# A change to a kernel

A Trainium2 kernel in raw Bass for eight cores. Each change is traced through the code before it is run; then its result is given, and at the end why.

## The inputs

From the reference program:

~~~python
D_MODEL = 2048
BATCH = 4
SEQ = 2048
DEPTH = 2
D_MIX = D_MODEL
D_BRANCH = D_MIX // 4
RWKV_HEAD = 64
RWKV_HEADS = D_BRANCH // RWKV_HEAD
RWKV_LORA_W = 64
RWKV_LORA_A = 64
RWKV_GN_EPS = 64e-5
ATT_HEAD = 64
ATT_Q_HEADS = D_BRANCH // ATT_HEAD
ATT_KV_HEADS = 2
ATT_GROUP = ATT_Q_HEADS // ATT_KV_HEADS
WINDOW = 128
ATT_BLOCK = WINDOW
NEG_INF = -1e30
POOL_WINDOWS = (2, 4, 8, 16)
POOL_GROUPS = len(POOL_WINDOWS)
POOL_CH = D_BRANCH // POOL_GROUPS
SGU_CHUNK = 128
SGU_GROUPS = 4
SGU_CH = D_BRANCH // SGU_GROUPS
LN_EPS = 1e-5
NORM_EPS = 1e-6
A_COLS = 3 * D_BRANCH + RWKV_LORA_W + RWKV_LORA_A
B_COLS = D_BRANCH + 2 * ATT_KV_HEADS * ATT_HEAD
C_COLS = D_BRANCH
D_COLS = 2 * D_BRANCH
G_COLS = D_MIX
D_IN = A_COLS + B_COLS + C_COLS + D_COLS + G_COLS
SPLITS = (A_COLS, A_COLS + B_COLS, A_COLS + B_COLS + C_COLS, A_COLS + B_COLS + C_COLS + D_COLS)
def setup_inputs(seed: int = 0) -> dict:
    key = jax.random.key(seed)
    ks = jax.random.split(key, 24)
    L = DEPTH
    nrm = lambda k, shape, s: jax.random.normal(k, shape, jnp.float32) * s
    return {
        'x': nrm(ks[0], (BATCH, SEQ, D_MODEL), 1.0),
        'pre_norm_w': 1.0 + nrm(ks[1], (L, D_MODEL), 0.02),
        'post_norm_w': 1.0 + nrm(ks[2], (L, D_MODEL), 0.02),
        'w_in': nrm(ks[3], (L, D_MODEL, D_IN), D_MODEL ** -0.5),
        'shift_mu': jax.random.uniform(ks[4], (L, A_COLS), jnp.float32),
        'rwkv_w0': jax.random.uniform(ks[5], (L, D_BRANCH), jnp.float32, -4.0, 1.0),
        'rwkv_w_up': nrm(ks[6], (L, RWKV_LORA_W, D_BRANCH), 0.1),
        'rwkv_a0': nrm(ks[7], (L, D_BRANCH), 0.1),
        'rwkv_a_up': nrm(ks[8], (L, RWKV_LORA_A, D_BRANCH), 0.1),
        'rwkv_k_k': 0.85 + nrm(ks[9], (L, D_BRANCH), 0.02),
        'rwkv_k_a': 1.0 + nrm(ks[10], (L, D_BRANCH), 0.02),
        'rwkv_r_k': nrm(ks[11], (L, RWKV_HEADS, RWKV_HEAD), 0.1),
        'rwkv_ln_w': 1.0 + nrm(ks[12], (L, D_BRANCH), 0.02),
        'rwkv_ln_b': nrm(ks[13], (L, D_BRANCH), 0.02),
        'attn_sinks': nrm(ks[14], (L, ATT_Q_HEADS), 0.5),
        'pool_w': nrm(ks[15], (L, POOL_GROUPS, POOL_CH, POOL_CH), POOL_CH ** -0.5),
        'pool_scale': 1.0 + nrm(ks[16], (L, D_BRANCH), 0.02),
        'sgu_norm_w': 1.0 + nrm(ks[17], (L, D_BRANCH), 0.02),
        'sgu_w': nrm(ks[18], (L, SGU_GROUPS, SGU_CHUNK, SGU_CHUNK), 0.5 * SGU_CHUNK ** -0.5),
        'sgu_b': 1.0 + nrm(ks[19], (L, SGU_GROUPS, SGU_CHUNK), 0.02),
        'w_out': nrm(ks[20], (L, D_MIX, D_MODEL), D_MIX ** -0.5),
    }
~~~

## The kernel

This version passes the check below. Parts that the changes do not touch are left out, as marked.

~~~python
import contextlib
import numpy as np
import ml_dtypes
import concourse.bass as bass
import concourse.mybir as mybir
from concourse.bass_utils import run_bass_kernel_spmd
F32 = mybir.dt.float32
BF16 = mybir.dt.bfloat16
AF = mybir.ActivationFunctionType
ALU = mybir.AluOpType
AX = mybir.AxisListType
D = 2048
SEQ = 2048
TB = 512
C0 = -0.6065306597126334
GN_EPS = 64e-5
LN_EPS = 1e-5
NORM_EPS = 1e-6
L = 2
NEG = -1e30
UNITS = [("F", 0, 0), ("F", 1, 0), ("F", 2, 0), ("S", 0, 1), ("F", 3, 0), ("S", 1, 1), ("R", 2, 1), ("R", 3, 1)]
NU = len(UNITS)
ROWS = {0: (0, 1024), 1: (1024, 2048)}
def lay(u):
    return UNITS[u][2]
def full(u):
    return UNITS[u][0] != "S"
def unit(kinds, block, layer):
    return [u for u in range(NU) if UNITS[u][0] in kinds and UNITS[u][1:] == (block, layer)][0]
def beside_light(u):
# ... lines 31 to 36 stand in the diff
            return v
    return -1
NT = 72
# ... lines 40 to 63 left out
    GCOLS["O%d" % _i] = (256 * _i, 256)
GNAMES = list(GCOLS)
for _i in range(5):
# ... lines 67 to 73 stand in the diff
def window(w):
    s = [[] for _ in range(NT)]
    small = [[] for _ in range(NT)]
    def put(t, u, *stage):
        if ok(u) and (full(u) or stage[0] not in FULL_ONLY):
            (s if stage[0] in CHAIN else small)[t].append((stage[0], u) + stage[1:])
# ... lines 80 to 98 left out
    for p, u, t in ((2, w, 2), (3, w, 11), (0, w + 1, 48), (1, w + 1, 56)):
        put(t + (1 if w < 0 and p == 0 else 2 * (p == 0)), u, "lora", p)
        for i, at in enumerate((3, 4) if w >= 0 else (0, 0) if p else (1, 1)):
            put(t + at, u, "pa", p, i)
        for i, at in enumerate((5, 6, 7)):
            put(t + at, u, "pb", p, i)
        put(t + 8 + 2 * (w < 0 and p == 0), u, "pc", p)
    put(49 if w >= 0 else 48, w + 1, "lo")
# ... lines 107 to 125 stand in the diff
    elif light:
        pre = ((20, 23, 24, 25), (20, 24, 26, 27), (25 + gat, 28, 29, 30), (27 + gat, 30, 31, 32))
    else:
        pre = ((33, 36, 37, 38), (35, 38, 41, 42), (39 + 2 * gat, 41 + 2 * gat, 42 + 2 * gat, 43 + 2 * gat), (42 + gat, 44 + gat, 45 + gat, 46 + gat))
    for i, (a, b, c, d) in enumerate(pre):
        put(a, w + 1, "ldn", i)
        put(b, w + 1, "n1", i)
        put(c, w + 1, "n2", i)
# ... lines 134 to 156 left out
def dense(w):
    back, light = ok(w - 1) and full(w - 1), ok(w) and not full(w)
    gat = ok(w + 1) and UNITS[w + 1][0] == "R"
    r = lambda t: t if back else 0
    d = [(w, "A2a", 2, 0, 5), (w, "A2b", 1, 0, 9), (w - 1, "GA1", 2, 3, 5), (w, "A3a", 2, 10, 14), (w, "A3b", 1, 10, 18)]
    if w < NU:
        d += [(w - 1, "O%d" % i, 2, 6, 39 if light else 25) for i in range(8)]
    else:
# ... lines 165 to 172 stand in the diff
    return [x for x in d if ok(x[0])]
def parts(u, g, c):
    if full(u):
# ... lines 176 to 291 left out
    def put(name, v):
        cb[:, slice(*CB[name])] = v
# ... lines 294 to 330 left out
        self.sem = stack.enter_context(nc.semaphore("s_" + name))
        self.n = 0
        self.at = {}
    def hit(self, *step):
        self.n += self.by
        self.at[step] = self.n
        return self.sem, self.by
    def mark(self, *step):
        self.at[step] = self.n
# ... lines 340 to 343 left out
    def wait_ge(self, sig, *step):
        n = sig.at.get(step, 0)
        if n > self.past.get(sig.name, 0):
            self.e.wait_ge(sig.sem, n)
            self.past[sig.name] = n
# ... lines 349 to 357 left out
def build():
    nc = bass.Bass("TRN2", target_bir_lowering=False)
    stack = contextlib.ExitStack()
    def din(name, shape, dt=F32):
        return nc.dram_tensor(name, list(shape), dt, kind="ExternalInput").ap()
    x_d = din("x", [SEQ, D])
# ... lines 364 to 366 left out
    postw_d = din("post_norm_w", [L, D])
# ... lines 368 to 381 left out
    out_d = nc.dram_tensor("out", [1024, D], F32, kind="ExternalOutput").ap()
    wsc = nc.dram_tensor("wsc", [L, len(GNAMES), 128, 16 * 256], BF16).ap()
    xs_d = [nc.dram_tensor("xs%d" % i, [1024, D], F32).ap() for i in range(2)]
    def sb(name, shape, dt=F32, stk=stack):
        return stk.enter_context(nc.sbuf_tensor("s_" + name, list(shape), dt))
    hT = [sb("hT%d" % i, [128, 16, TB], BF16) for i in range(2)]
    yT = sb("yT", [128, 16, TB], BF16)
    wbuf = [sb("wbuf%d" % i, [128, 16 * 256], BF16) for i in range(NW)]
# ... lines 390 to 396 stand in the diff
    nhalf = sb("nhalf", [128, 8])
    sk = sb("sk", [128, L * 8])
# ... lines 399 to 409 left out
    pw = sb("pw", [128, D])
    nsm = sb("nsm", [128, 8, 4])
# ... lines 412 to 419 left out
    bv = [sb("bv%d" % p, [128, TB], BF16) for p in range(4)]
# ... lines 421 to 426 left out
    LR = [sb("LR%d" % i, [128, 2, 2, 256], BF16) for i in range(2)]
# ... lines 428 to 448 left out
    with contextlib.ExitStack() as st:
        xt = [sb("xt%d" % i, [128, D], F32, st) for i in range(2)]
    tr, tk_, tv, tw, tcs, tav, te = [sb("t_" + n, [128, TB]) for n in ("r", "k", "v", "w", "cs", "av", "e")]
    rkp = sb("rkp", [128, TB], BF16)
    sq = sb("sq", [128, TB], BF16)
# ... lines 454 to 470 left out
    S0, S1, S2, PA, PB = PS[0:5]
    PR = PS[5:8]
# ... lines 473 to 481 stand in the diff
    def pc(u, off, n=1):
        l = lay(u)
        return pcol[:, l * NPC + off: l * NPC + off + n]
    def dc(u, off, n=1):
        l = lay(u)
        return dcol[:, l * NDC + off: l * NDC + off + n]
    SIGS = []
    def sig(name, by=1):
        s = Sig(nc, stack, name, by)
        SIGS.append(s)
        return s
    p_ch, a_ch, v_ch = sig("pe_chunk"), sig("act_chunk"), sig("dve_chunk")
    p_ln, a_ln, v_ln, g_ln = sig("pe_lane"), sig("act_lane"), sig("dve_lane"), sig("pool_lane")
    p_pr, a_pr, v_pr = sig("pe_prep"), sig("act_prep"), sig("dve_prep")
    p_at, a_at, v_at, g_at = sig("pe_att"), sig("act_att"), sig("dve_att"), sig("pool_att")
    p_nm, a_nm, v_nm, g_nm = sig("pe_norm"), sig("act_norm"), sig("dve_norm"), sig("pool_norm")
    p_pl, a_pl, v_pl, g_pl = sig("pe_pool"), sig("act_pool"), sig("dve_pool"), sig("pool_pool")
    p_sg, v_sg, g_sg = sig("pe_sgu"), sig("dve_sgu"), sig("pool_sgu")
    v_set, g_set = sig("dve_set"), sig("pool_set")
    d_cb, d_cst, d_wl, d_stg = sig("dma_bf16_const", 16), sig("dma_const", 16), sig("dma_lora", 16), sig("dma_stage", 16)
# ... lines 502 to 513 stand in the diff
    def wait_bank(q, *user):
        if LASTUSE[user] is None:
            return
# ... lines 517 to 522 stand in the diff
        elif k == "LW":
            q.wait_ge(a_pr, *a, "sgw")
        elif k == "LA":
            q.wait_ge(a_pr, *a, "av")
        elif k == "SS":
            q.wait_ge(v_pr, *a, "bmax")
        elif k == "BO":
            q.wait_ge(v_pr, *a, "bv")
# ... lines 531 to 538 left out
        elif k == "NT":
            q.wait_ge(a_nm, *a, "hT")
        elif k == "bd":
            q.wait_ge(a_pl, *a, "pd")
        elif k == "pm":
            q.wait_ge(v_pl, *a, "y")
        elif k == "sg":
            q.wait_ge(v_sg, *a, "s")
# ... lines 547 to 555 stand in the diff
        W = GCOLS[g][1]
        wt = wbuf[j % NW][:, 0:16 * W].rearrange("p (k n) -> p k n", k=16)
        if part == 0:
            q.wait_ge(d_cast[j % NW], j)
            q.wait_ge(d_w[j % NW], j)
            if g[0] in "OP":
                q.wait_ge(v_ch, u, "GA1", 1)
# ... lines 563 to 565 left out
        P = bank("ch", u, g, c)
# ... lines 567 to 580 left out
        elif g[0] in "OPCV":
            src = yT if g[0] in "OP" else h
# ... lines 583 to 618 left out
    def pe_lane(q, kind, u, g, k=0):
# ... lines 620 to 626 left out
        if kind == "ltrb":
            q.wait_ge(v_pr, u, pr[1], "B")
            for e_, P in ((0, PA), (1, PB)):
# ... lines 630 to 634 left out
                rows = slice(e_ * 64, (e_ + 1) * 64)
# ... lines 636 to 728 left out
    def pe_att(q, kind, u, i, g=0, e_=0):
# ... lines 730 to 732 left out
        if kind == "S":
# ... lines 734 to 742 left out
            P = bank("S", u, i, g, e_)
# ... lines 744 to 757 left out
        elif kind == "T":
            q.wait_ge(a_at, u, i, g, 1, "x")
            wait_bank(q, "T", u, i, g)
            P = bank("T", u, i, g)[:, :].bitcast(BF16)
# ... lines 762 to 767 left out
        elif kind == "V":
# ... lines 769 to 771 left out
            P = bank("V", u, i)
# ... lines 773 to 783 left out
        elif kind == "OT":
            q.wait_ge(v_at, u, i, "ot")
            wait_bank(q, "OT", u, i)
            P = bank("OT", u, i)[:, :].bitcast(BF16)
# ... lines 788 to 790 left out
    def pe_norm(q, u, i):
        q.wait_ge(v_nm, u, i, "xn")
        xb = xin(u, i).bitcast(BF16)
        for h in range(2):
            wait_bank(q, "NT", u, i, h)
            P = bank("NT", u, i, h)[:, :].bitcast(BF16)
# ... lines 797 to 800 left out
    def pe_pool(q, kind, u, g):
        e, l = q.e, lay(u)
        if kind == "bd":
            q.wait_ge(a_ch, u, "C1", 1)
            wait_bank(q, "bd", u, g)
            P = bank("bd", u, g)
# ... lines 807 to 863 left out
    def act_chunk(q, u, g, c):
        e, par = q.e, u % 2
        P = bank("ch", u, g, c)
# ... lines 867 to 877 left out
        elif g[0] == "A" or (g, c) == ("X0", 0):
            ci, dst = shift_of(g, c)
# ... lines 880 to 901 left out
        elif g[0] == "C":
            q.wait_ge(v_nm, before(u), 1, "o3")
            h0 = int(g[1]) * 256
            e.copy(out=ztok[:, 2 * c:2 * c + 2, h0:h0 + 256], in_=P[:, :].rearrange("p (a n) -> p a n", a=2)).then_inc(*a_ch.hit(u, g, c))
        elif g[0] == "V":
            q.wait_ge(v_nm, before(u), 3, "o3")
            h0 = int(g[1]) * 256
            e.activation(out=vraw[:, 2 * c:2 * c + 2, h0:h0 + 256], in_=P[:, :].rearrange("p (a n) -> p a n", a=2), func=AF.Gelu).then_inc(*a_ch.hit(u, g, c))
        elif g[0] == "U":
            q.wait_ge(v_nm, before(u), 3, "o3")
            e.activation(out=ug[2 * int(g[1]) + c][:, :], in_=P[:, :], func=AF.Gelu).then_inc(*a_ch.hit(u, g, c))
        elif g[0] == "G":
            n = GN[u, g, c]
# ... lines 915 to 927 stand in the diff
        e = q.e
        if kind == "lo":
            q.wait_ge(v_ch, u, "X0", 0)
            q.wait_ge(p_pr, u - 1, 3, "w")
            e.activation(out=lora_t[0:64, :], in_=tr[0:64, :], func=AF.Tanh).then_inc(*a_pr.hit(u, "lora"))
# ... lines 933 to 961 left out
    def act_lane(q, kind, u, g, k=0):
# ... lines 963 to 980 left out
    def act_att(q, kind, u, i, g=0, e_=0):
        e = q.e
        alone = first(u) and i == 0
        if kind == "S":
            P = bank("S", u, i, g, e_)
# ... lines 986 to 989 left out
            for cc in range(2):
                h = 4 * g + 2 * cc + e_
                c0 = 128 if alone else 0
                ins = e.activation(out=Pt[e_][:, cc, c0:256], in_=P[:, cc * 256 + c0:(cc + 1) * 256], func=AF.Exp, bias=nm[i % 2][:, h:h + 1],
                                   accum_out=sm[i % 2][:, h:h + 1])
# ... lines 995 to 1007 left out
        elif kind == "OT":
            q.wait_ge(p_at, u, i, "OT")
            wait_yT(q, u)
            e.copy(out=yT[:, 4:8, i * 128:(i + 1) * 128], in_=bank("OT", u, i)[:, :].bitcast(BF16)[:, 0:512].rearrange("p (c t) -> p c t", c=4))\
                .then_inc(*a_at.hit(u, i, "y"))
    def act_norm(q, kind, u, i):
# ... lines 1014 to 1031 stand in the diff
            else:
                junk = hT[u % 2][:, :, i * 128:(i + 1) * 128]
            e.activation(out=junk, in_=src.rearrange("p (k t) -> p k t", k=16), func=AF.Square, scale=float(D) ** -0.5,
                         accum_out=nsm[:, n, 0:1]).then_inc(*a_nm.hit(u, i, kind))
        elif kind == "n3":
            for h in range(2):
                q.wait_ge(p_nm, u, i, h)
                q.wait_ge(a_nm, u, i, "n1")
# ... lines 1040 to 1082 left out
    def dve_chunk(q, u, g, c):
        e, l = q.e, lay(u)
        P = bank("ch", u, g, c)
# ... lines 1086 to 1089 left out
        elif g[0] == "A" or (g, c) == ("X0", 0):
            ci, dst = shift_of(g, c)
            out = dst
            q.wait_ge(a_ch, u, g, c)
# ... lines 1094 to 1097 left out
            mu0 = dc(u, MUF + ci) if u and full(u) and not full(before(u, layer=True)) else pc(u, MU + ci)
            e.scalar_tensor_tensor(out=out[:, 0:1], in0=carry[:, l, ci:ci + 1], scalar=mu0, in1=dst[:, 0:1], op0=ALU.mult, op1=ALU.add)\
                .then_inc(*v_ch.hit(u, g, c, "c0"))
# ... lines 1101 to 1106 stand in the diff
            k = "ABCD".index(g[1]) * 4 + h
            q.wait_ge(a_ch, u, g, c)
            if g[1] == "A":
                q.wait_ge(v_ln, (u, 3 + 4 * int(g[2])), "yt")
                wait_yT(q, u)
                e.scalar_tensor_tensor(out=yT[:, k, :], in0=bv[h][:, :], scalar=pc(u, LNB + h), in1=sgt[n % 2][:, :], op0=ALU.add, op1=ALU.mult)\
                    .then_inc(*v_ch.hit(u, g, c))
# ... lines 1114 to 1121 left out
    def dve_prep(q, kind, u, p=0, half=0):
        e = q.e
        if kind == "lo":
            q.wait_ge(v_ch, u, "X0", 0)
            q.wait_ge(p_pr, u - 1, 3, "a")
            e.tensor_copy(out=lora_t[64:128, :], in_=tr[64:128, :]).then_inc(*v_pr.hit(u, "lora"))
            return
        pp = prevP(u, p)
        if kind == "pa" and half == 0:
            q.wait_ge(a_pr, u, p, "sgw")
# ... lines 1132 to 1138 stand in the diff
            e.tensor_tensor(out=te[:, :].rearrange("p (c t) -> p c t", c=4), in0=tcs[:, :].rearrange("p (c t) -> p c t", c=4),
                            in1=tcs[:, 63:512:128].unsqueeze(2).to_broadcast([128, 4, 128]), op=ALU.subtract).then_inc(*v_pr.hit(u, p, "cc"))
            q.wait_ge(v_pr, u, p, "cc")
            e.scalar_tensor_tensor(out=tw[:, :], in0=te[:, :], scalar=-1.0, in1=tw[:, :], op0=ALU.add, op1=ALU.subtract).then_inc(*v_pr.hit(u, p, "pw"))
            q.wait_ge(a_pr, u, p, "rho")
            q.wait_ge(v_ln, (u - 1, 4 * (p // 2) + 2), "H")
            e.tensor_tensor(out=srho[:, p, 0:3], in0=sC[:, p, 0:3], in1=rho[:, p, 1:4], op=ALU.mult).then_inc(*v_pr.hit(u, p, "srho"))
# ... lines 1146 to 1183 left out
    def dve_lane(q, kind, u, g, k=0):
# ... lines 1185 to 1191 left out
        if kind == "ltrb":
            q.wait_ge(v_pr, u, pr[1], "beta")
            q.wait_ge(p_ln, prevG(*M), "Y")
            for e_, P in ((0, PA), (1, PB)):
                q.wait_ge(p_ln, G, "ltrb", e_)
                for pi in range(2):
                    ins = e.scalar_tensor_tensor(out=LR[b][:, e_, pi, 0:nt], in0=P[:, pi * 256:pi * 256 + nt], scalar=beta[:, pr[pi], ch, e_:e_ + 1], in1=m2,
# ... lines 1199 to 1210 left out
        elif kind == "hb":
# ... lines 1212 to 1215 left out
            for pi in range(2):
                if u and full(u) and not full(before(u, layer=True)):
                    ins = e.tensor_scalar(out=Hb[b][:, pi, :], in0=Hc[:, l, pr[pi], :], scalar1=rho[:, pr[pi], 0:1], scalar2=flag[:, 0:1], op0=ALU.mult, op1=ALU.mult)
                else:
                    ins = e.tensor_scalar(out=Hb[b][:, pi, :], in0=Hc[:, l, pr[pi], :], scalar1=rho[:, pr[pi], 0:1], scalar2=None, op0=ALU.mult)
# ... lines 1221 to 1232 left out
        elif kind == "post":
# ... lines 1234 to 1237 left out
            for pi in range(2):
                p = pr[pi]
                src = S2[:, 256 + pi * 128:256 + (pi + 1) * 128]
                if ch < 3:
                    ins = e.scalar_tensor_tensor(out=Hb[1 - b][:, pi, :], in0=src, scalar=srho[:, p, ch:ch + 1], in1=C_("bd"), op0=ALU.mult, op1=ALU.mult)
                else:
                    ins = e.scalar_tensor_tensor(out=Hc[:, l, p, :], in0=src, scalar=sC[:, p, 3:4], in1=C_("bd"), op0=ALU.mult, op1=ALU.mult)
            ins.then_inc(*v_ln.hit(G, "H"))
        elif kind == "gn1":
# ... lines 1247 to 1249 left out
            for hh in range(4):
                ins = e.bn_stats(out=st6[:, hh, :], in_=PB[:, hh * 64:(hh + 1) * 64])
            ins.then_inc(*v_ln.hit(G, "st"))
            q.wait_ge(v_ln, G, "st")
            for hh in range(4):
                ins = e.bn_aggr(out=mv[:, hh, :], in_=st6[:, hh, :])
# ... lines 1256 to 1259 left out
        elif kind == "gn2":
# ... lines 1261 to 1263 left out
            for hh in range(4):
                ins = e.tensor_scalar(out=yh[:, hh * 64:(hh + 1) * 64], in0=PB[:, hh * 64:(hh + 1) * 64], scalar1=mv[:, hh, 0:1], scalar2=grs[:, hh:hh + 1],
                                      op0=ALU.subtract, op1=ALU.mult)
            ins.then_inc(*v_ln.hit(G, "yn"))
        elif kind == "yt":
            q.wait_ge(p_ln, G, "yt")
            q.wait_ge(v_pr, u, pr[1], "bv")
            for pi in range(2):
                p = pr[pi]
                ins = e.scalar_tensor_tensor(out=bv[p][:, csl], in0=PA[:, :].bitcast(BF16)[:, pi * 128:(pi + 1) * 128], scalar=pc(u, LNW + p), in1=bv[p][:, csl],
                                             op0=ALU.mult, op1=ALU.add)
            ins.then_inc(*v_ln.hit(G, "yt"))
    def dve_att(q, kind, u, i, g=0, e_=0):
        e, l = q.e, lay(u)
        alone = first(u) and i == 0
        n_, s_ = nm[i % 2], sm[i % 2]
# ... lines 1280 to 1288 left out
        elif kind == "V":
            q.wait_ge(v_at, u, i, 1, 1, "nm")
            q.wait_ge(v_at, *((u, i - 1, "den") if i else (before(u), 3, "den")))
            e.tensor_tensor(out=es[:, :], in0=sk[:, l * 8:l * 8 + 8], in1=n_[:, :], op=ALU.add).then_inc(*v_at.hit(u, i, "sa"))
            q.wait_ge(a_at, u, i, "es")
            e.tensor_tensor(out=den[:, :], in0=s_[:, :], in1=es[:, :], op=ALU.add).then_inc(*v_at.hit(u, i, "den"))
            q.wait_ge(v_at, u, i, "den")
            e.reciprocal(out=den[:, :], in_=den[:, :]).then_inc(*v_at.hit(u, i, "rden"))
            q.wait_ge(v_at, u, i, "rden")
            q.wait_ge(p_at, u, i, "V")
            q.wait_ge(p_at, *((u, i - 1, "OT") if i else (before(u), 3, "OT")))
# ... lines 1300 to 1311 stand in the diff
            q.wait_ge(g_nm, u, i, "n1")
            q.wait_ge(d_pw, u, "pre")
            q.wait_ge(a_nm, u, i, "n1")
            e.scalar_tensor_tensor(out=xin(u, i).bitcast(BF16)[:, 0:D], in0=xin(u, i), scalar=nsm[:, i, 3:4], in1=pw[:, :], op0=ALU.mult, op1=ALU.mult)\
                .then_inc(*v_nm.hit(u, i, "xn"))
        elif kind == "o2":
            q.wait_ge(g_nm, u, i, "o1")
            q.wait_ge(d_pw, u, "post")
            e.scalar_tensor_tensor(out=o[:, i, :], in0=o[:, i, :], scalar=nsm[:, 4 + i, 3:4], in1=pw[:, :], op0=ALU.mult, op1=ALU.mult)\
# ... lines 1321 to 1329 stand in the diff
        q.wait_ge(g_set, "state")
        for st in STAGES:
# ... lines 1332 to 1342 left out
                dve_prep(q, kind, *a)
            elif kind in ("ltrb", "akrk", "tk", "hb", "sv", "post", "gn1", "gn2", "yt"):
# ... lines 1345 to 1351 stand in the diff
                q.wait_ge(p_pl, u, g, "pm")
                wait_yT(q, u)
                e.tensor_scalar(out=yT[:, 8 + g, :], in0=bank("pm", u, g)[:, :], scalar1=pc(u, PSC + g), scalar2=None, op0=ALU.mult).then_inc(*v_pl.hit(u, g, "y"))
            elif kind == "dn" and a[2] == 0:
                u, i = a[:2]
                q.wait_ge(a_ch, u, "V1", i // 2)
                q.wait_ge(v_sg, *((u, i - 1, "mv") if i else (before(u), 3, "vn")))
                e.bn_stats(out=dst6[:, :], in_=vraw[:, i, :]).then_inc(*v_sg.hit(u, i, "st"))
# ... lines 1360 to 1376 left out
                e.scalar_tensor_tensor(out=sT[:, :].rearrange("p (i t) -> p i t", i=4), in0=bank("sg", u, g)[:, :].rearrange("p (i t) -> p i t", i=4),
                                       scalar=pc(u, SNW + g), in1=brep[:, g:g + 1, :].to_broadcast([128, 4, 128]), op0=ALU.mult, op1=ALU.add)\
# ... lines 1379 to 1383 left out
    def pool_cast(q, j):
# ... lines 1385 to 1390 left out
        if j >= NW:
            q.wait_ge(p_ch, *JL[j - NW], LASTC[JL[j - NW]])
            q.wait_ge(d_scr[j % NW], j - NW)
        c0, W = GCOLS[g]
        src = (wout_d if g[0] == "O" else win_d)[l, :, 16 * c0:16 * (c0 + W)]
        q.e.dma_start(out=wbuf[j % NW][:, 0:16 * W], in_=src).then_inc(*d_cast[j % NW].hit(j))
    def pool_prog(q):
        e = q.e
# ... lines 1399 to 1405 stand in the diff
            kind, a = st[0], st[1:]
            if kind == "ch":
# ... lines 1408 to 1410 left out
            elif kind in ("n1", "o1"):
                u, i = a
                n = i if kind == "n1" else 4 + i
                q.wait_ge(v_nm, u, i, kind)
# ... lines 1415 to 1425 stand in the diff
                q.wait_ge(v_ln, G, "ve")
                q.wait_ge(v_ln, M if M[0] < 0 or full(M[0]) else (before(G[0]), 7), "yn")
                e.tensor_tensor(out=grs[:, :], in0=gve[:, :], in1=nhalf[:, 0:4], op=ALU.pow).then_inc(*g_ln.hit(G, "rs"))
            elif kind == "dn" and a[2] == 0:
                u, i = a[:2]
                q.wait_ge(v_sg, u, i, "ve")
                q.wait_ge(v_sg, before(u), i, "vn")
                e.tensor_tensor(out=drs[:, i:i + 1], in0=dve_[:, i:i + 1], in1=nhalf[:, 0:1], op=ALU.pow).then_inc(*g_sg.hit(u, i))
# ... lines 1434 to 1438 left out
                e.tensor_copy(out=kprev[:, l, :, :], in_=kcur[u % 2][:, :, 384:512]).then_inc(*g_at.hit(u, "kp"))
            elif kind == "zp":
                u, l = a[0], lay(a[0])
                q.wait_ge(p_pl, u, 3, "bd")
                q.wait_ge(a_ch, u, "C1", 1)
                e.tensor_copy(out=zprev[:, l, :], in_=ztok[:, 3, :]).then_inc(*g_pl.hit(u, "zp"))
            elif kind == "o3" and a[0] == NU - 1:
                store_tile(q, *a)
            elif kind in ("ldo", "ldn"):
                u, i = a
                if UNITS[u][0] == "R":
# ... lines 1450 to 1459 stand in the diff
        u, g = JL[j]
        l = lay(u)
# ... lines 1462 to 1464 left out
        W = GCOLS[g][1]
        q.wait_ge(p_ch, *JL[j - NW], LASTC[JL[j - NW]])
        q.wait_ge(d_scr[j % NW], j - NW)
        q.wait_ge(d_scr[f % NW], f)
        q.e.dma_start(out=wbuf[j % NW][:, 0:16 * W], in_=wsc[l, GNAMES.index(weights(g)), :, 0:16 * W]).then_inc(*d_w[j % NW].hit(j))
# ... lines 1470 to 1509 stand in the diff
                d_cst.mark("all")
                e.dma_start(out=pw[:], in_=prew_d[0:1, :].partition_broadcast(128)).then_inc(*d_pw.hit(0, "pre"))
# ... lines 1512 to 1523 left out
        e.dma_start(out=triu[:], in_=tril_d[:, :]).then_inc(*d_stg.hit())
        d_stg.mark("all")
# ... lines 1526 to 1532 stand in the diff
        for st in STAGES:
            kind, a = st[0], st[1:]
            if kind == "ch":
                u, g, c = a
                l, j = lay(u), J[u, g]
                if j == 0 and c == FIRSTC[u, g]:
                    sp_stage(q)
                if c == FIRSTC[u, g] and KEPT[l, weights(g)] == j:
                    W = GCOLS[g][1]
                    q.wait_ge(d_cast[j % NW], j)
                    e.dma_start(out=wsc[l, GNAMES.index(g), :, 0:16 * W], in_=wbuf[j % NW][:, 0:16 * W]).then_inc(*d_scr[j % NW].hit(j))
                if c == LASTC[u, g]:
                    sp_load(q, j + NW)
# ... lines 1546 to 1560 stand in the diff
                    b = UNITS[u][1]
# ... lines 1562 to 1570 stand in the diff
                u, l = a[0], lay(a[0])
                q.wait_ge(v_sg, before(u), 3, "s")
                e.dma_start(out=brep[:].rearrange("p g i -> p (g i)"), in_=sgub_d[l:l + 1, :].partition_broadcast(128)).then_inc(*d_br.hit(u))
# ... lines 1574 to 1576 left out
                elif not full(before(u, layer=True)):
                    q.wait_ge(v_nm, before(u), 3, "o3")
                    q.wait_ge(v_sg, before(u), 3, "y")
# ... lines 1580 to 1587 stand in the diff
        prog(Queue(Dry()))
    for s in SIGS:
        s.n = 0
# ... lines 1591 to 1657 left out
~~~

## The check

Each version is built for the chip and then run in the instruction-level simulator with its race detector on. The run must end, and the outputs must be finite and agree with the reference within bounds. A version can fail by a data race, a semaphore race, a deadlock, NaN or inf, wrong values, a read of memory that it has not written, or a refusal by the build. The simulator fills memory that was never written with NaN and refuses most reads of bytes that still belong to an earlier tile.

## Change 1, to the kernel above

~~~diff
--- before.py
+++ after.py
@@ -31,6 +31,8 @@
     return u >= 0 and u + 1 < NU and not full(u + 1)
 def first(u):
     return u == 0
+def folded(u):
+    return u >= 0 and full(u) and not beside_light(u)
 def before(u, par=False, layer=False):
     for v in range(u - 1, -1, -1):
         if (lay(v) == lay(u)) if layer else (full(v) and (not par or (u - v) % 2 == 0)):
@@ -67,7 +69,7 @@
     GCOLS["P%d" % _i] = GCOLS["O%d" % _i]
 def weights(g):
     return "O" + g[1] if g[0] == "P" else g
-FULL_ONLY = ("gn1", "gn2", "yt", "ldo", "o1", "o2", "o3", "S", "T", "V", "OT", "kp", "bd", "pm", "dn", "sg", "zp")
+FULL_ONLY = ("gn1", "gn2", "yt", "ldo", "ldp", "o1", "o2", "os", "o3", "S", "T", "V", "OT", "kp", "bd", "pm", "dn", "sg", "zp")
 CHAIN = ("hb", "z0", "sv", "post")
 def ok(u):
     return 0 <= u < NU
@@ -107,19 +109,28 @@
     back, light = ok(w - 1) and full(w - 1), ok(w) and not full(w)
     gat = ok(w - 1) and UNITS[w - 1][0] == "R"
     if w == NU:
-        post = ((None, 14, 15, 16), (None, 16, 17, 18), (None, 27, 28, 29), (None, 28, 29, 30))
+        post = ((None, 14), (None, 15), (None, 27), (None, 28))
     elif light:
         post = ((33, 40, 41, 42), (33, 42, 43, 44), (44, 44, 45, 46), (46, 46, 47, 48))
     else:
-        post = ((20, 26, 27, 28), (20, 28, 29, 30), (29 + 2 * gat, 30, 31, 32 + gat), (31 + 2 * gat, 32, 33, 34 + gat))
-    for i, (a, b, c, d) in enumerate(post):
+        post = ((20, 27), (20, 28), (25, 29 + gat), (25, 30 + gat))
+    for i, at in enumerate(post):
         if w < NU:
-            put(a, w - 1, "ldo", i)
+            put(at[0], w - 1, "ldo", i)
         if w == NU - 1:
             put(36 + i, w, "ldo", i)
-        put(b, w - 1, "o1", i)
-        put(c, w - 1, "o2", i)
-        put(d, w - 1, "o3", i)
+        if folded(w - 1):
+            if w == NU and i in (0, 2):
+                put(at[1] - 1, w - 1, "os", i, i + 2)
+            elif w < NU and i == 0:
+                put(26, w - 1, "os", 0, 4)
+            put(at[1], w - 1, "o3", i)
+        elif back:
+            put(at[1], w - 1, "o1", i)
+            put(at[2], w - 1, "o2", i)
+            put(at[3], w - 1, "o3", i)
+    if ok(w) and folded(w):
+        put(36 if w == NU - 1 else 66, w, "ldp")
     gat = ok(w + 1) and UNITS[w + 1][0] == "R"
     if w < 0:
         pre = ((33, 34, 35, 37), (33, 36, 37, 39), (33, 38, 39, 41), (33, 40, 41, 43))
@@ -165,8 +176,8 @@
         d += [(w - 1, "O%d" % i, (0,), 6, 12) for i in range(8)]
         d += [(w - 1, g, (1,), 13, 25) for g in ("O5", "O6", "O7", "P0", "P1", "P2", "P3", "P4")]
     d += [(w, "X1", 2, 0, 25)] * first(w)
-    d += [(w, "Q0", 2, r(26), 29), (w, "Q1", 2, r(26), 30), (w, "C0", 2, r(31), 34), (w, "C1", 2, r(31), 35), (w, "V0", 2, r(35), 40), (w, "V1", 2, r(35), 42),
-          (w, "U0", 2, r(35), 47), (w, "U1", 2, r(35), 49)]
+    d += [(w, "Q0", 2, r(26), 29), (w, "Q1", 2, r(26), 30), (w, "C0", 2, r(29), 34), (w, "C1", 2, r(29), 35), (w, "V0", 2, r(31), 40), (w, "V1", 2, r(31), 42),
+          (w, "U0", 2, r(31), 47), (w, "U1", 2, r(31), 49)]
     d += [(w + 1, "X0", 2, 33 if light else 47 + gat, 48), (w + 1, "A0a", 2, 50, 52), (w + 1, "A0b", 1, 50, 55), (w + 1, "A1a", 2, 57 if w < 0 else 56, 60), (w + 1, "A1b", 1, 57 if w < 0 else 56, 63)]
     d += [(w, "GA0", 2, 39, 71), (w, "GC0", 2, 45, 71), (w, "GC1", 2, 45, 71), (w + 1, "X1", 2, 33 if light else 48, 71)][:4 if w >= 0 else 3]
     d += [(w, g, 2, 57, 71) for g in ("GD0", "GD1")] + [(w, g, 2, 66, 71) for g in ("GB0", "GB1")]
@@ -390,7 +401,8 @@
     cb = sb("cb", [128, NCB], BF16)
     pcol = sb("pcol", [128, L * NPC])
     dcol = sb("dcol", [128, L * NDC])
-    ones = sb("ones", [128, 128])
+    one = sb("one", [128, 1])
+    ssq = sb("ssq", [128, 4, 8])
     flag = sb("flag", [128, 1])
     idx = sb("idx", [128, 4], mybir.dt.uint32)
     distF = sb("distF", [128, 256], BF16)
@@ -473,9 +485,9 @@
     def xin(u, i):
         return o[:, i, :] if u == 0 and i >= 2 else xt[i % 2][:, :]
     def xres(u, i):
-        if u == NU - 1 and i >= 2:
-            return hT[(u + 1) % 2][:, 8 * (i % 2):8 * (i % 2) + 8, :].rearrange("p k t -> p (k t)").bitcast(F32)
-        return yT[:, 8 * (i % 2):8 * (i % 2) + 8, :].rearrange("p k t -> p (k t)").bitcast(F32) if beside_light(u) else xt[i % 2][:, :]
+        if i < 2 and not beside_light(u):
+            return xt[i][:, :]
+        return (hT[(u + 1) % 2] if u == NU - 1 else yT)[:, 8 * (i % 2):8 * (i % 2) + 8, :].rearrange("p k t -> p (k t)").bitcast(F32)
     def C_(name, a=0, b=None):
         lo, hi = CB[name]
         return cb[:, lo + a:(hi if b is None else lo + b)]
@@ -502,12 +514,10 @@
     d_w = [sig("dma_w%d" % i, 16) for i in range(NW)]
     d_cast = [sig("dma_cast%d" % i, 16) for i in range(NW)]
     d_scr = [sig("dma_scratch%d" % i, 16) for i in range(NW)]
-    d_x = [sig("dma_x%d" % i, 16) for i in range(2)]
-    d_xs = [sig("dma_first_x%d" % i, 16) for i in range(2)]
-    d_gx = [sig("dma_gather%d" % i, 16) for i in range(2)]
+    d_x = [sig("dma_x%d" % i, 16) for i in range(4)]
+    d_gx = [sig("dma_gather%d" % i, 16) for i in range(4)]
     d_end = sig("dma_last_out", 16)
-    d_gl = [sig("dma_last_x%d" % i, 16) for i in range(2)]
-    d_o = [sig("dma_out%d" % i, 16) for i in range(2)]
+    d_o = [sig("dma_out%d" % i, 16) for i in range(4)]
     d_pw, d_br, d_fb = sig("dma_normw", 16), sig("dma_sgub", 16), sig("dma_bfirst", 16)
     def bank(*user):
         return PR[BANK[user]]
@@ -517,6 +527,8 @@
         k, a = LASTUSE[user][0], LASTUSE[user][1:]
         if k == "ch":
             if a[1][0] == "A" or a[1:] == ("X0", 0):
+                q.wait_ge(v_ch, *a)
+            elif a[1][0] in "OP" and folded(a[0]):
                 q.wait_ge(v_ch, *a)
             else:
                 q.wait_ge(a_ch, *a)
@@ -547,9 +559,14 @@
     def wait_yT(q, u):
         v = before(u)
         q.wait_ge(p_ch, v, "O7", 1)
-        if beside_light(v):
-            for i in (2, 3):
-                q.wait_ge(d_o[i % 2], v, i)
+        for i in range(0 if beside_light(v) else 2, 4):
+            q.wait_ge(d_o[i], v, i)
+    def o_free(q, u):
+        q.wait_ge(p_at, u, 3, "OT")
+        q.wait_ge(p_pl, u, 3, "pm")
+        q.wait_ge(g_pl, u, "zp")
+        q.wait_ge(p_sg, u, 3)
+        q.wait_ge(v_sg, u, 3, "y")
     def pe_chunk(q, u, g, c, part, of):
         e = q.e
         j = J[u, g]
@@ -915,13 +932,17 @@
             if n >= 2:
                 q.wait_ge(v_ch, *GATES[n - 2])
             e.activation(out=sgt[n % 2][:, :], in_=P[:, :], func=AF.Silu).then_inc(*a_ch.hit(u, g, c))
+        elif folded(u):
+            n = int(g[1])
+            q.wait_ge(v_nm, before(u), 0, "os")
+            for t in (2 * c, 2 * c + 1):
+                h0 = (t - 2 * c) * 256
+                ins = e.activation(out=hT[u % 2][:, 2 * n:2 * n + 2, t * 128:(t + 1) * 128], in_=P[:, h0:h0 + 256].rearrange("p (k t) -> p k t", k=2), func=AF.Square,
+                                   scale=float(D) ** -0.5, accum_out=ssq[:, t, n:n + 1])
+            ins.then_inc(*a_ch.hit(u, g, c))
         else:
             if (g, c) == ("O0", 0):
-                q.wait_ge(p_at, u, 3, "OT")
-                q.wait_ge(p_pl, u, 3, "pm")
-                q.wait_ge(g_pl, u, "zp")
-                q.wait_ge(p_sg, u, 3)
-                q.wait_ge(v_sg, u, 3, "y")
+                o_free(q, u)
             h0 = int(g[1]) * 256
             e.copy(out=o[:, 2 * c:2 * c + 2, h0:h0 + 256], in_=P[:, :].rearrange("p (a n) -> p a n", a=2)).then_inc(*a_ch.hit(u, g, c))
     def act_prep(q, kind, u, p=0, half=0):
@@ -1014,18 +1035,19 @@
         e = q.e
         if kind in ("n1", "o1"):
             if kind == "n1":
-                q.wait_ge(d_xs[i % 2] if u == 0 and i >= 2 else d_x[i % 2], u, i, "n")
-                q.wait_ge(d_gx[i % 2], u, i, "n")
+                q.wait_ge(d_x[i], u, i, "n")
+                q.wait_ge(d_gx[i], u, i, "n")
                 if u > 1:
                     q.wait_ge(p_ch, *LASTIN[u - 2])
                 src = xin(u, i)
                 n = i
             else:
-                q.wait_ge(a_ch, u, *(("O7", 1) if u < NU - 1 else ("O7", 0) if i < 2 else ("P4", 1)))
+                q.wait_ge(a_ch, u, "O7", 1)
                 src = o[:, i, :]
                 n = 4 + i
             q.wait_ge(v_nm, u - 1 if kind == "n1" else before(u), i, kind)
-            if kind == "o1" and beside_light(u):
+            if kind == "o1":
+                q.wait_ge(v_nm, before(u), 0, "os")
                 q.wait_ge(a_nm, u, i - 1, "o1")
                 q.wait_ge(p_at, u, 3, 1, 1, "S")
                 junk = qTb[:, :, :].rearrange("p c (k t) -> p (c k) t", k=4)
@@ -1101,6 +1123,14 @@
             e.scalar_tensor_tensor(out=out[:, 1:TB], in0=P[:, 0:TB - 1], scalar=pc(u, MU + ci), in1=dst[:, 1:TB], op0=ALU.mult, op1=ALU.add)
             q.wait_ge(v_ch, u, g, c, "c0")
             e.tensor_copy(out=carry[:, l, ci:ci + 1], in_=P[:, TB - 1:TB]).then_inc(*v_ch.hit(u, g, c))
+        elif g[0] in "OP" and folded(u):
+            if (g, c) == ("O0", 0):
+                o_free(q, u)
+            q.wait_ge(a_ch, u, g, c)
+            q.wait_ge(d_pw, u, "post")
+            h0 = int(g[1]) * 256
+            e.tensor_tensor(out=o[:, 2 * c:2 * c + 2, h0:h0 + 256], in0=P[:, :].rearrange("p (a n) -> p a n", a=2), in1=pw[:, h0:h0 + 256].unsqueeze(1).to_broadcast([128, 2, 256]),
+                            op=ALU.mult).then_inc(*v_ch.hit(u, g, c))
         elif g[0] == "G":
             n = GN[u, g, c]
             h = int(g[2]) * 2 + c
@@ -1132,7 +1162,7 @@
             q.wait_ge(v_pr, pp[0], pp[1], "B")
             for ch in range(4):
                 s_ = slice(ch * 128, (ch + 1) * 128)
-                ins = e.tensor_tensor_scan(out=tcs[:, s_], data0=ones[:, :], data1=tw[:, s_], initial=0.0, op0=ALU.add, op1=ALU.add)
+                ins = e.tensor_tensor_scan(out=tcs[:, s_], data0=one[:, 0:1].to_broadcast([128, 128]), data1=tw[:, s_], initial=0.0, op0=ALU.add, op1=ALU.add)
             ins.then_inc(*v_pr.hit(u, p, "cs"))
         elif kind == "pa":
             q.wait_ge(v_pr, u, p, "cs")
@@ -1300,12 +1330,20 @@
             q.wait_ge(v_nm, before(u), 0, "o3")
             e.tensor_tensor(out=ot[:, :].rearrange("p (h c) -> p h c", h=8), in0=bank("V", u, i)[:, :].rearrange("p (h c) -> p h c", h=8),
                             in1=den[:, :].unsqueeze(2).to_broadcast([128, 8, 64]), op=ALU.mult).then_inc(*v_at.hit(u, i, "ot"))
-    def dve_norm(q, kind, u, i):
+    def dve_norm(q, kind, u, i, j=0):
         e = q.e
+        if kind == "os":
+            q.wait_ge(a_ch, u, *(("O7", 1) if u < NU - 1 else ("O7", 0) if i < 2 else ("P4", 1)))
+            v = before(u)
+            q.wait_ge(g_nm, *((u, 0, "os") if i else (v, 0, "os") if folded(v) else (v, 3, "o1")))
+            e.tensor_reduce(out=nsm[:, 4 + i:4 + j, 0], in_=ssq[:, i:j, :], axis=AX.X, op=ALU.add).then_inc(*v_nm.hit(u, i, "ss"))
+            q.wait_ge(v_nm, u, i, "ss")
+            e.tensor_scalar(out=nsm[:, 4 + i:4 + j, 2], in0=nsm[:, 4 + i:4 + j, 0], scalar1=NORM_EPS, scalar2=None, op0=ALU.add).then_inc(*v_nm.hit(u, i, "os"))
+            return
         if kind in ("n1", "o1"):
             n = i if kind == "n1" else 4 + i
             q.wait_ge(a_nm, u, i, kind)
-            q.wait_ge(g_nm, u - 1 if kind == "n1" else before(u), i, kind)
+            q.wait_ge(g_nm, u - 1 if kind == "n1" else before(u), i if kind == "n1" or not folded(before(u)) else 0, kind if kind == "n1" or not folded(before(u)) else "os")
             e.tensor_scalar(out=nsm[:, n, 2:3], in0=nsm[:, n, 0:1], scalar1=NORM_EPS, scalar2=None, op0=ALU.add)\
                 .then_inc(*v_nm.hit(u, i, kind))
         elif kind == "n2":
@@ -1321,9 +1359,13 @@
                 .then_inc(*v_nm.hit(u, i, "o2"))
         elif kind == "o3":
             q.wait_ge(v_nm, u, i, "o2")
-            q.wait_ge(d_x[i % 2], u, i, "o")
-            q.wait_ge(d_gl[i % 2] if u == NU - 1 and i >= 2 else d_gx[i % 2], u, i, "o")
-            e.tensor_tensor(out=xres(u, i), in0=xres(u, i), in1=o[:, i, :], op=ALU.add).then_inc(*v_nm.hit(u, i, "o3"))
+            q.wait_ge(d_x[i], u, i, "o")
+            q.wait_ge(d_gx[i], u, i, "o")
+            if folded(u):
+                q.wait_ge(g_nm, u, i - i % 2 if u == NU - 1 else 0, "os")
+                e.scalar_tensor_tensor(out=xres(u, i), in0=o[:, i, :], scalar=nsm[:, 4 + i, 3:4], in1=xres(u, i), op0=ALU.mult, op1=ALU.add).then_inc(*v_nm.hit(u, i, "o3"))
+            else:
+                e.tensor_tensor(out=xres(u, i), in0=xres(u, i), in1=o[:, i, :], op=ALU.add).then_inc(*v_nm.hit(u, i, "o3"))
     def dve_prog(q):
         e = q.e
         dve_set(q)
@@ -1345,7 +1387,7 @@
                 dve_lane(q, kind, *a)
             elif kind in ("S", "V"):
                 dve_att(q, kind, *a)
-            elif kind in ("n1", "n2", "o1", "o2", "o3"):
+            elif kind in ("n1", "n2", "o1", "o2", "os", "o3"):
                 dve_norm(q, kind, *a)
             elif kind == "pm":
                 u, g = a
@@ -1399,7 +1441,7 @@
         e.memset(nhalf[:], -0.5)
         for tl in (Hc, carry, kprev, vprev):
             e.memset(tl[:], 0.0)
-        e.memset(ones[:], 1.0)
+        e.memset(one[:], 1.0)
         e.memset(zprev[:], 0.0).then_inc(*g_set.hit("state"))
         q.wait_ge(g_set, "state")
         for st in STAGES:
@@ -1415,11 +1457,17 @@
                 if kind == "n1":
                     q.wait_ge(v_nm, u - 1, i, "xn")
                 else:
-                    q.wait_ge(v_nm, before(u), i, "o2")
+                    q.wait_ge(v_nm, before(u), *((3, "o3") if folded(before(u)) else (i, "o2")))
                 e.tensor_tensor(out=nsm[:, n, 3:4], in0=nsm[:, n, 2:3], in1=nhalf[:, 0:1], op=ALU.pow).then_inc(*g_nm.hit(u, i, kind))
                 if st == ("n1", 0, 1):
                     for j in range(NW):
                         pool_cast(q, j)
+            elif kind == "os":
+                u, i, j = a
+                q.wait_ge(v_nm, u, i, "os")
+                v = before(u)
+                q.wait_ge(v_nm, v, 3, "o3")
+                e.tensor_tensor(out=nsm[:, 4 + i:4 + j, 3], in0=nsm[:, 4 + i:4 + j, 2], in1=nhalf[:, 0:j - i], op=ALU.pow).then_inc(*g_nm.hit(u, i, "os"))
             elif kind == "gn1":
                 G = a
                 M = prevG(*G)
@@ -1450,10 +1498,10 @@
                     x_wait(q, kind, u, i)
                     r0 = UNITS[u][1] - 2
                     for v in (unit("F", r0, 0), unit("F", r0 + 2, 0)):
-                        q.wait_ge(d_o[i % 2], v, i)
+                        q.wait_ge(d_o[i], v, i)
                     q.wait_ge(d_cst, "all")
                     e.indirect_dma_start(out=xres(u, i) if kind == "ldo" else xin(u, i), out_offset=None, in_=xs_d[r0][:, :], in_offset=bass.IndirectOffsetOnAxis(ap=idx[:, i:i + 1], axis=0))\
-                        .then_inc(*(d_gl if u == NU - 1 and kind == "ldo" and i >= 2 else d_gx)[i % 2].hit(u, i, kind[2]))
+                        .then_inc(*d_gx[i].hit(u, i, kind[2]))
     def sp_load(q, j):
         if j >= len(JL):
             return
@@ -1470,40 +1518,35 @@
     def rows(d, r, i):
         return d[r * TB + i * 128:r * TB + (i + 1) * 128, :]
     def x_wait(q, kind, u, i):
-        if kind == "ldo" and u == NU - 1 and i < 2:
-            q.wait_ge(d_o[i % 2], u - 1, i + 2)
-            q.wait_ge(p_pr, u, 3, "bo")
-            q.wait_ge(a_pr, u, 3, "sq")
-            q.wait_ge(v_pr, u, 3, "bv")
+        if kind == "ldo" and i < 2 and not beside_light(u):
+            v = u if u == NU - 1 else u + 1
+            if u == NU - 1:
+                q.wait_ge(d_o[i], u - 1, i)
+            else:
+                q.wait_ge(p_nm, v, 3, 1)
+            q.wait_ge(p_pr, v, 3, "bo")
+            q.wait_ge(a_pr, v, 3, "sq")
+            q.wait_ge(v_pr, v, 3, "bv")
         elif kind == "ldo" and u == NU - 1:
             q.wait_ge(p_ch, *LASTIN[u - 1])
-            q.wait_ge(a_nm, u - 1, 3, "o1")
-        elif kind == "ldo" and beside_light(u):
-            if i < 2:
+            q.wait_ge(v_nm, u - 1, 0, "os")
+        elif kind == "ldo":
+            if i >= 2 and beside_light(u):
+                q.wait_ge(d_o[i - 2], u, i - 2)
+            else:
                 q.wait_ge(p_ch, u, "O7", 1)
-            else:
-                q.wait_ge(d_o[i % 2], u, i - 2)
-        elif kind == "ldo":
-            if i < 2:
-                q.wait_ge(p_pr, u + 1, 3, "bo")
-                q.wait_ge(a_pr, u + 1, 3, "sq")
-                q.wait_ge(v_pr, u + 1, 3, "bv")
-                q.wait_ge(p_nm, u + 1, 3, 1)
-            else:
-                q.wait_ge(d_o[i % 2], u, i - 2)
+        elif i < 2:
+            if not beside_light(u - 2):
+                q.wait_ge(d_o[i], u - 2, i)
+            q.wait_ge(v_pr, u - 1, 3, "bv")
+            q.wait_ge(p_pr, u - 1, 3, "bo")
+            q.wait_ge(p_nm, u - 1, 3, 1)
         else:
-            if i < 2:
-                if not beside_light(u - 2):
-                    q.wait_ge(d_o[i % 2], u - 2, i + 2)
-                q.wait_ge(v_pr, u - 1, 3, "bv")
-                q.wait_ge(p_pr, u - 1, 3, "bo")
-                q.wait_ge(p_nm, u - 1, 3, 1)
-            else:
-                q.wait_ge(p_nm, u, i - 2, 1)
+            q.wait_ge(p_nm, u, i - 2, 1)
     def sp_first(q):
         e = q.e
         for i in range(4):
-            e.dma_start(out=xin(0, i), in_=rows(x_d, 0, i)).then_inc(*(d_x if i < 2 else d_xs)[i % 2].hit(0, i, "n"))
+            e.dma_start(out=xin(0, i), in_=rows(x_d, 0, i)).then_inc(*d_x[i].hit(0, i, "n"))
             if i == 0:
                 for tl, src in ((pcol, pcol_d[:, :]), (sk, sink_d[0:1, :].partition_broadcast(128)), (flag, flag_d[:, :]), (idx, idx_d[:, :]), (distF, distF_d[:, :])):
                     e.dma_start(out=tl[:], in_=src).then_inc(*d_cst.hit())
@@ -1526,7 +1569,7 @@
     def store_tile(q, u, i):
         q.wait_ge(v_nm, u, i, "o3")
         b = UNITS[u][1]
-        q.e.dma_start(out=rows(out_d, b - 2, i) if lay(u) else rows(xs_d[b % 2], b // 2, i), in_=xres(u, i)).then_inc(*(d_end if u == NU - 1 else d_o[i % 2]).hit(u, i))
+        q.e.dma_start(out=rows(out_d, b - 2, i) if lay(u) else rows(xs_d[b % 2], b // 2, i), in_=xres(u, i)).then_inc(*(d_end if u == NU - 1 else d_o[i]).hit(u, i))
     def sp_prog(q):
         e = q.e
         sp_first(q)
@@ -1546,15 +1589,14 @@
             elif kind in ("ldo", "ldn") and st[:2] != ("ldn", 0):
                 u, i = a
                 l = lay(u)
-                if i == 0 and kind == "ldo":
-                    q.wait_ge(v_nm, u + 2 if beside_light(u) else u + 1, 3, "xn")
-                    q.wait_ge(v_nm, before(u), 3, "o2")
+                if i == 0 and kind == "ldo" and beside_light(u):
+                    q.wait_ge(v_nm, u + 2, 3, "xn")
                     e.dma_start(out=pw[:], in_=postw_d[l:l + 1, :].partition_broadcast(128)).then_inc(*d_pw.hit(u, "post"))
-                elif i == 0:
-                    q.wait_ge(v_nm, u - 3, 3, "o2")
+                elif i == 0 and kind == "ldn":
+                    q.wait_ge(v_nm, u - 1, 3, "xn")
                     if full(u - 1):
-                        q.wait_ge(v_nm, u - 2, 3, "o2")
-                    q.wait_ge(v_nm, u - 1, 3, "xn")
+                        v = u - 2 if full(u - 2) else u - 3
+                        q.wait_ge(*((v_ch, v, "O7", 1) if folded(v) else (v_nm, v, 3, "o2")))
                     e.dma_start(out=pw[:], in_=prew_d[l:l + 1, :].partition_broadcast(128)).then_inc(*d_pw.hit(u, "pre"))
                 if UNITS[u][0] != "R":
                     x_wait(q, kind, u, i)
@@ -1562,9 +1604,18 @@
                     src = rows(x_d, b, i)
                     if l:
                         src = rows(xs_d[b % 2], b // 2, i)
-                        q.wait_ge(d_o[i % 2], unit("F", b, 0), i)
+                        q.wait_ge(d_o[i], unit("F", b, 0), i)
                     dst = xres(u, i) if kind == "ldo" else xin(u, i)
-                    e.dma_start(out=dst, in_=src).then_inc(*d_x[i % 2].hit(u, i, kind[2]))
+                    e.dma_start(out=dst, in_=src).then_inc(*d_x[i].hit(u, i, kind[2]))
+            elif kind == "ldp":
+                u, l = a[0], lay(a[0])
+                q.wait_ge(v_nm, u + 1 if u < NU - 1 else u, 3, "xn")
+                v = before(u)
+                if u == NU - 1:
+                    q.wait_ge(v_ch, v, "O7", 1)
+                elif v >= 0 and beside_light(v):
+                    q.wait_ge(v_nm, v, 3, "o2")
+                e.dma_start(out=pw[:], in_=postw_d[l:l + 1, :].partition_broadcast(128)).then_inc(*d_pw.hit(u, "post"))
             elif kind == "o3" and a[0] < NU - 1:
                 store_tile(q, *a)
             elif kind == "z0" and a[1] == 0 and full(a[0]):
@@ -1580,8 +1631,8 @@
                     e.dma_start(out=sT[:, :], in_=fbF_d[:, 0:1024].bitcast(F32)).then_inc(*d_fb.hit(u, "hi"))
                     q.wait_ge(d_fb, u, "hi")
                     e.dma_start(out=fbprev[:, :], in_=fbF_d[:, 1024:1536]).then_inc(*d_fb.hit(u))
-        for i in range(2):
-            q.wait_ge(d_o[i], NU - 2, 2 + i)
+        for i in range(4):
+            q.wait_ge(d_o[i], NU - 2, i)
         q.wait_ge(d_end, NU - 1, 3)
     progs = [pe_prog, act_prog, dve_prog, pool_prog, sp_prog]
     for prog in progs:
~~~

### Trace

1. The hunks.
 - `folded(u)`. `UNITS` makes units 3 and 5 light and 2 and 4 `beside_light`, so the folded units are 0, 1, 6 and 7. `FULL_ONLY` gains `ldp` and `os`.
 - `window`: new post tables, `os`, `ldp`. `dense`: C from 29, V and U from 31.
 - SBUF: `ones` (512 bytes a partition) becomes `one` (4) plus `ssq` (128).
 - `xres`: tiles 2 and 3 go to `yT`, or to `hT[0]` for unit 7.
 - Semaphores: `d_x`, `d_gx`, `d_o` become four each; `d_xs` and `d_gl` go.
 - `wait_bank`, `wait_yT`, `o_free`.
 - `act_chunk`: a Square from PSUM into `hT[u % 2]`, with sums into `ssq`. `dve_chunk`: `o` = PSUM times `pw`.
 - `dve_norm`: `os` and a fused `o3`. Pool: `os` pow. Scan over a broadcast `one`.
 - `x_wait`, `store_tile`, `pw` loads, the final waits.

2. Stage tables. Two-element rows are used when `w` is not light. `elif back` reads `at[2]` only for w-1 = 2 or 4, hence w = 3 or 5, both light with four-element rows. For w = 4 and 6, w-1 is a light unit and `back` is false. For w = -1 neither branch runs. Indexing closes.

3. Arithmetic. The old result is x + o·rs·pw with rs from the mean of o². The new Square uses `scale=float(D) ** -0.5` on raw PSUM. Eight groups n = 0..7 fill `ssq[:, t, 0:8]` for t = 2c, 2c+1, and the reduce over the last axis gives the mean square. DVE stores P·pw, and `o3` multiplies by `nsm[:, 4 + i, 3:4]` and adds x. The value is the same. For P groups `int(g[1])` gives the same column block. `nhalf` is 8 wide, so `0:j - i` of 2 or 4 fits.

4. PSUM bank. ACT reads it, then DVE reads it after `q.wait_ge(a_ch, u, g, c)`. Do two readers collide, or does PE overwrite early? The Trainium skill's PSUM page counts read against read as a collision, but that wait orders them. The PE's `wait_bank` uses `v_ch` for folded O and P groups, which comes after both. The DVE product has one PSUM input, and `pw` is in SBUF. Closed.

5. `hT[u % 2]` as junk. PE reads of unit u's input end with `GA1` (steps 3 to 5), before O at 6. PE order, with ACT evacuating after the matmul, covers the read; the exact `p_ch` wait in `act_chunk` stands in omitted lines. The next writer is `n1` of u+2, for u = 0 and 1, at step 36 or so of window u+1. Its load waits `d_o[i], u - 2, i`; that store follows `o3`, then Pool `os`, then DVE `os`, then `a_ch` of O7. So it is ordered. For unit 6 the next writer is `ldo` of unit 7, which waits `v_nm, u - 1, 0, "os"`. Closed.

6. `ssq` and `nsm`. Square of unit 1 waits `os` of 0, and of 7 waits `os` of 6. For 6 `before` is 4, without an `os`; unit 1's `os` lies far behind, through `o3` and its stores. In `os`, the reduce's `ss` is waited before the add. Column 2 waits Pool's earlier read through `g_nm` (6 names (4, 3, "o1"), 7 names (6, 0, "os")). Column 3 waits `v_nm, v, 3, "o3"`. `o1` of unit 2 reads the `os` step of unit 1. Closed.

7. Does `o3` read `o` before DVE's own product lands? The waits name `a_ch`, not `v_ch`. The Trainium skill says a same-engine read-after-write needs a semaphore. However, `os` is issued on DVE after the products, `v_nm` of `os` is waited by Pool, and `o3` waits Pool's `g_nm`. VectorE is a strict FIFO, so a wait on a later DVE instruction covers the earlier product. In window 8 tiles 0 and 1 come from c = 0 (steps 6 to 12, `os` at 13); tiles 2 and 3 end with P4 and `os` at 26.

8. The writer of `o` moves from ACT to DVE. `o_free` now runs on DVE, and the wait on `a_ch` of O0 adds all earlier ACT work. Later ACT writes of C wait `o3` 1, and V and U wait `o3` 3. With gat `o3` 3 is at 31 and V may start at 31; the old pair was 35 and 35. C is at 29 after `o3` 1 at 28, as 31 followed 30. The relations are unchanged.

9. `yT` as residual store. `ldo` 2 and 3 at step 25 wait `p_ch, u, "O7", 1`. Writers of the next unit's `yT` wait `d_o[2]` and `d_o[3]` in `wait_yT`. Would a DVE writer wait before `o3` at step 30? `GA0` starts at 39 and C at 29, so `pm` follows later; attention's exact steps are omitted, but Q begins at 26. No cycle is visible.

10. `xt`. Folded tiles 0 and 1 stay there. `ldo` waits the transposes of u+1 and its prep 3; the next `ldn` waits `d_o[i], u - 2, i`. Unit 7 waits `d_o[i], u - 1, i`. Closed.

11. `pw`. `ldn` 1 finds no earlier post step. `ldp` 0 waits `xn` (1, 3). `ldn` 2 has v = 0 and waits `v_ch, 0, "O7", 1`. `ldp` 1 waits `xn` (2, 3). `ldn` 3 has v = 1. `ldn` 5 has v = 2 and waits `o2`. `ldp` 6 waits `o2` of 4 and `xn` (7, 3). `ldp` 7 waits `v_ch, 6, "O7", 1`. Every load follows all readers of the previous one, so `d_pw` is never shared by two transfers in flight. `ldp` at 66 or 36 precedes O in the next window.

12. `d_x` and `d_o`, each per tile. `ldo` (0, 2) against `ldn` (2, 2): SP waits `o3` (0, 2) for its store first. `ldo` (1, i) follows `p_nm` (2, 3). `d_o[2]` of 0 is waited in `wait_yT` before unit 1's O. The final waits cover units 6 and 7. Closed.

13. `d_gx[2]`: `ldo` (6, 2), then `ldo` (7, 2) at step 38 of window 7, where the old code had `d_gl`. Is Pool's second gather issued after the first has been waited for? Its own `x_wait` gives only `LASTIN` and `os` of 6, both before `o3` (6, 2). `ldo` (7, 1) at 37 waits `d_o[1]` (6, 1), which implies `o3` 1 only. A Pool `gn1` between steps 31 and 38 would wait `v_ln` from DVE after `o3` (6, 2) and (6, 3) and so order it. There are eight lane groups in 72 steps, about one each nine steps, but their step table is omitted. This stays the one open point.

14. Scan. `one[:, 0:1].to_broadcast([128, 128])` has step 0, a read only. `one` is set before `g_set` "state", which DVE waits on. SBUF use shrinks. Two semaphores are added.

15. Weighing. Values, PSUM order, `pw`, `yT` and `hT` all close. The riskiest new access is the residual of tiles 2 and 3 in `yT`, closed by `for i in range(0 if beside_light(v) else 2, 4):` in `wait_yT`. The remaining risk is a semaphore race on `d_gx[2]` or `d_gx[3]` for unit 7, which a lane stage on Pool most likely orders. The forecast is a pass.

Verdict before the run: it passes the check (chance of passing: 73 in 100).

### Result

The version passed the check. It also gave the right result on a Trainium2 chip.

## Why change 1 passed

A near version failed with a data race:

~~~text
PsumBankConflict: PSUM bank conflict (core 0): DVE READ(ps7) and the earlier Activation READ(ps7) both use PSUM bank 7, partitions 0-31, and nothing orders them: the earlier instruction is Activation instruction #273 and engine DVE is only synchronized with Activation instructions through #269.
Prior Instruction I-22074 : ACT Activation out=[dt.bfloat16@s_hT0_set:[[8192, 128], [512, 2], [1, 128]], dt.float32@s_ssq_set:[[32, 128], [1, 1]]] in=[dt.float32@ps7_set:[[512, 128], [1, 256]], 0, 0.02209708691207961, 0] func=ActivationFunctionType.Square 
[cut]
~~~

From that version to this one:

~~~diff
--- before.py
+++ after.py
@@ -530,5 +530,4 @@
                 q.wait_ge(v_ch, *a)
             elif a[1][0] in "OP" and folded(a[0]):
-                q.wait_ge(a_ch, *a)
                 q.wait_ge(v_ch, *a)
             else:
@@ -1128,5 +1127,5 @@
             if (g, c) == ("O0", 0):
                 o_free(q, u)
-            q.wait_ge(p_ch, u, g, c)
+            q.wait_ge(a_ch, u, g, c)
             q.wait_ge(d_pw, u, "post")
             h0 = int(g[1]) * 256
~~~

For a folded unit two engines read one chunk's PSUM bank: ACT squares `P` and sums the squares into `ssq`, and DVE multiplies the same `P` by `pw` into `o`. The Trainium skill's PSUM page counts any two engines on one bank and quadrant at the same time as a collision, a ScalarE read beside a VectorE read included.

In `dve_chunk`, `q.wait_ge(a_ch, u, g, c)` makes DVE start after the increment on the second of the chunk's two Squares, so the reads follow one another. The near version waited there with `q.wait_ge(p_ch, u, g, c)`. That says the matmul is done and orders nothing between the two readers.

Its message names exactly this pair: a DVE READ(ps7) and the Activation READ(ps7) of instruction #273, a Square with an output in `s_ssq_set`, with DVE synchronized only through #269.

The changed wait also makes one wait enough for PE. The near `wait_bank` needed both `a_ch` and `v_ch`. Now the DVE product comes after the Square, so `v_ch` alone covers both readers before PE reuses the bank.

The rule comes from the skill page and the message; the order comes from the code.

The trace in hindsight. The forecast was right. Step 4 decided it: it asked whether the two readers collide and closed that with `q.wait_ge(a_ch, u, g, c)`, the line whose absence failed the near version. Step 15 ranked the `yT` residual as riskiest, while the near run points at the bank. Step 5 left the exact `p_ch` wait, step 9 the attention steps and step 13 the lane table to omitted lines. The pass shows that the detector found no race at those places, the `d_gx` gathers of unit 7 included; the printed parts do not show which line orders those gathers.

To carry over. When a change gives a PSUM bank a second reader on another engine, check that this reader waits on the first reader's signal and not only on the matmul's, and that PE's reuse wait covers the later of the two.
